# Query scaling moved into the projection, and the stick-breaking query split moved from VectorE to ScalarE and GpSimd

A Trainium2 kernel in raw Bass, reviewed for correctness before it was run.

## The reference

~~~python
import jax
import jax.numpy as jnp
from jax import lax
import numpy as np
D_MODEL = 1024
BATCH = 1
SEQ = 4096
DEPTH = 1
CHUNK = 64
HEAD_DIM = 64
SWA_HEADS = 6
SWA_KV_HEADS = 2
SWA_WINDOW = 128
SWA_WIN_CHUNKS = SWA_WINDOW // CHUNK
ROPE_THETA = 10000.0
MLSTM_HEADS = 4
MLSTM_HEAD_DIM = 96
MLSTM_CONV = 4
SB_HEADS = 4
SB_HEAD_DIM = 64
SB_BLOCK = 128
EPS = 1e-6
W_A = SWA_HEADS * HEAD_DIM
W_KV = SWA_KV_HEADS * HEAD_DIM
W_B = MLSTM_HEADS * MLSTM_HEAD_DIM
W_C = SB_HEADS * SB_HEAD_DIM
D_MIX = W_A + W_B + W_C
PROJ_SIZES = (W_A, W_KV, W_KV, W_A, W_B, W_B, W_B, MLSTM_HEADS, MLSTM_HEADS, W_B, W_B, W_C, W_C, W_C, W_C)
N_IN = sum(PROJ_SIZES)
kernel_name = 'hybrid_swa_mlstm_stickbreaking_block'
def _rmsnorm(x, g):
    xf = x.astype(jnp.float32)
    y = xf * lax.rsqrt(jnp.mean(xf * xf, axis=-1, keepdims=True) + EPS)
    return (y * g.astype(jnp.float32)).astype(x.dtype)
def _heads(t, n):
    B, S, W = t.shape
    return t.reshape(B, S, n, W // n).transpose(0, 2, 1, 3)
def _merge(t):
    B, H, S, d = t.shape
    return t.transpose(0, 2, 1, 3).reshape(B, S, H * d)
def _rope(t):
    S, d = t.shape[2], t.shape[3]
    inv = ROPE_THETA ** (-jnp.arange(0, d, 2, dtype=jnp.float32) / d)
    ang = jnp.arange(S, dtype=jnp.float32)[:, None] * inv[None, :]
    cos, sin = jnp.cos(ang), jnp.sin(ang)
    tf = t.astype(jnp.float32)
    t1, t2 = tf[..., : d // 2], tf[..., d // 2:]
    return jnp.concatenate([t1 * cos - t2 * sin, t2 * cos + t1 * sin], axis=-1).astype(t.dtype)
def _swa_attention(q, k, v, sinks):
    B, Hq, S, d = q.shape
    Hkv = k.shape[1]
    grp = Hq // Hkv
    nc = S // CHUNK
    K = SWA_WIN_CHUNKS * CHUNK
    qc = q.reshape(B, Hkv, grp, nc, CHUNK, d)
    def band(t):
        tc = t.reshape(B, Hkv, nc, CHUNK, d)
        prev = [jnp.pad(tc, ((0, 0), (0, 0), (w, 0), (0, 0), (0, 0)))[:, :, :nc]
                for w in range(SWA_WIN_CHUNKS - 1, 0, -1)]
        return jnp.concatenate(prev + [tc], axis=3)
    kb, vb = band(k), band(v)
    s = jnp.einsum('bhgcqd,bhckd->bhgcqk', qc, kb).astype(jnp.float32) * (d ** -0.5)
    offs = jnp.repeat(jnp.arange(SWA_WIN_CHUNKS - 1, -1, -1), CHUNK)
    valid = (jnp.arange(nc)[:, None] - offs[None, :]) >= 0
    s = jnp.where(valid[:, None, :], s, -1e30)
    sink = jnp.broadcast_to(sinks.astype(jnp.float32).reshape(1, Hkv, grp, 1, 1, 1), s.shape[:-1] + (1,))
    p = jax.nn.softmax(jnp.concatenate([s, sink], axis=-1), axis=-1)[..., :K]
    o = jnp.einsum('bhgcqk,bhckd->bhgcqd', p.astype(vb.dtype), vb)
    return o.reshape(B, Hq, S, d)
def _causal_dwconv(x, w, b):
    taps = w.shape[0]
    S = x.shape[1]
    xp = jnp.pad(x, ((0, 0), (taps - 1, 0), (0, 0)))
    out = b
    for j in range(taps):
        out = out + xp[:, j:j + S, :] * w[j]
    return out
def _mlstm(q, k, v, i_pre, f_pre):
    B, H, S, dh = q.shape
    nc = S // CHUNK
    L = CHUNK
    f32 = jnp.float32
    qc = q.astype(f32).reshape(B, H, nc, L, dh)
    kc = k.astype(f32).reshape(B, H, nc, L, dh) * (dh ** -0.5)
    vc = v.astype(f32).reshape(B, H, nc, L, dh)
    ig = i_pre.astype(f32).reshape(B, H, nc, L)
    logf = jax.nn.log_sigmoid(f_pre.astype(f32)).reshape(B, H, nc, L)
    bcum = jnp.cumsum(logf, axis=-1)
    causal = jnp.tril(jnp.ones((L, L), dtype=bool))
    dlog = jnp.where(causal, bcum[..., :, None] - bcum[..., None, :] + ig[..., None, :], -jnp.inf)
    g = bcum[..., -1]
    wlog = g[..., None] - bcum + ig
    m_loc = jnp.max(wlog, axis=-1)
    wexp = jnp.exp(wlog - m_loc[..., None])
    c_loc = jnp.einsum('bhcl,bhcld,bhcle->bhcde', wexp, kc, vc)
    n_loc = jnp.einsum('bhcl,bhcld->bhcd', wexp, kc)
    def step(carry, xs):
        c_st, n_st, m_st = carry
        g_c, ml_c, cl_c, nl_c = xs
        m_new = jnp.maximum(g_c + m_st, ml_c)
        a = jnp.exp(g_c + m_st - m_new)
        bb = jnp.exp(ml_c - m_new)
        c_new = a[..., None, None] * c_st + bb[..., None, None] * cl_c
        n_new = a[..., None] * n_st + bb[..., None] * nl_c
        return (c_new, n_new, m_new), (c_st, n_st, m_st)
    init = (jnp.zeros((B, H, dh, dh), f32), jnp.zeros((B, H, dh), f32), jnp.zeros((B, H), f32))
    xs = (jnp.moveaxis(g, 2, 0), jnp.moveaxis(m_loc, 2, 0), jnp.moveaxis(c_loc, 2, 0), jnp.moveaxis(n_loc, 2, 0))
    _, (c_prev, n_prev, m_prev) = lax.scan(step, init, xs)
    c_prev = jnp.moveaxis(c_prev, 0, 2)
    n_prev = jnp.moveaxis(n_prev, 0, 2)
    m_prev = jnp.moveaxis(m_prev, 0, 2)
    inter_log = bcum + m_prev[..., None]
    m_t = jnp.maximum(inter_log, jnp.max(dlog, axis=-1))
    w_inter = jnp.exp(inter_log - m_t)
    p = jnp.exp(dlog - m_t[..., None]) * jnp.einsum('bhctd,bhcsd->bhcts', qc, kc)
    num = w_inter[..., None] * jnp.einsum('bhctd,bhcde->bhcte', qc, c_prev) + jnp.einsum('bhcts,bhcse->bhcte', p, vc)
    nq = w_inter * jnp.einsum('bhctd,bhcd->bhct', qc, n_prev) + jnp.sum(p, axis=-1)
    denom = jnp.maximum(jnp.abs(nq), jnp.exp(-m_t))
    h = num / denom[..., None]
    return h.reshape(B, H, S, dh)
def _stick_breaking(q, k, v):
    B, H, S, d = q.shape
    nb = S // SB_BLOCK
    scale = d ** -0.5
    kf = k.astype(jnp.float32)
    vf = v.astype(jnp.float32)
    qb = q.astype(jnp.float32).reshape(B, H, nb, SB_BLOCK, d).transpose(2, 0, 1, 3, 4)
    key_pos = jnp.arange(S)
    def block(args):
        q_blk, blk = args
        z = jnp.einsum('bhqd,bhkd->bhqk', q_blk, kf) * scale
        q_pos = blk * SB_BLOCK + jnp.arange(SB_BLOCK)
        before = key_pos[None, :] < q_pos[:, None]
        u = jnp.where(before, jax.nn.log_sigmoid(-z), 0.0)
        rem = lax.cumsum(u, axis=3, reverse=True) - u
        a = jnp.where(before, jnp.exp(jax.nn.log_sigmoid(z) + rem), 0.0)
        return jnp.einsum('bhqk,bhkd->bhqd', a, vf)
    out = lax.map(block, (qb, jnp.arange(nb)))
    return out.transpose(1, 2, 0, 3, 4).reshape(B, H, S, d)
def _layer(x, norm_g, w_in, w_out, q_norm_g, k_norm_g, sinks, conv_w, conv_b, gate_b, mlstm_norm_g):
    h = _rmsnorm(x, norm_g)
    proj = h @ w_in
    idx = [int(i) for i in np.cumsum(PROJ_SIZES)[:-1]]
    (qa, ka, va, za, qm, km, vm, im, fm, om, zm, qs, ks, vs, zs) = jnp.split(proj, idx, axis=-1)
    q_a = _rope(_rmsnorm(_heads(qa, SWA_HEADS), q_norm_g))
    k_a = _rope(_rmsnorm(_heads(ka, SWA_KV_HEADS), k_norm_g))
    v_a = _heads(va, SWA_KV_HEADS)
    y_a = _merge(_swa_attention(q_a, k_a, v_a, sinks)) * jax.nn.silu(za)
    qk_m = jax.nn.silu(_causal_dwconv(jnp.concatenate([qm, km], axis=-1), conv_w, conv_b))
    q_m, k_m = jnp.split(qk_m, 2, axis=-1)
    i_pre = (im + gate_b[:MLSTM_HEADS]).transpose(0, 2, 1)
    f_pre = (fm + gate_b[MLSTM_HEADS:]).transpose(0, 2, 1)
    h_m = _mlstm(_heads(q_m, MLSTM_HEADS), _heads(k_m, MLSTM_HEADS), _heads(vm, MLSTM_HEADS), i_pre, f_pre)
    h_m = _rmsnorm(h_m, mlstm_norm_g[:, None, :])
    y_b = _merge(h_m).astype(x.dtype) * jax.nn.sigmoid(om) * jax.nn.silu(zm)
    o_c = _stick_breaking(_heads(qs, SB_HEADS), _heads(ks, SB_HEADS), _heads(vs, SB_HEADS))
    y_c = _merge(o_c).astype(x.dtype) * jax.nn.silu(zs)
    y = jnp.concatenate([y_a.astype(x.dtype), y_b, y_c], axis=-1)
    return x + y @ w_out
def setup_inputs(seed: int = 0) -> dict:
    key = jax.random.key(seed)
    ks = jax.random.split(key, 13)
    f32 = jnp.float32
    x = jax.random.normal(ks[0], (BATCH, SEQ, D_MODEL), f32)
    norm_g = 1.0 + 0.05 * jax.random.normal(ks[1], (DEPTH, D_MODEL), f32)
    w_in = jax.random.normal(ks[2], (DEPTH, D_MODEL, N_IN), f32) * (D_MODEL ** -0.5)
    w_out = jax.random.normal(ks[3], (DEPTH, D_MIX, D_MODEL), f32) * (D_MIX ** -0.5)
    q_norm_g = 1.0 + 0.05 * jax.random.normal(ks[4], (DEPTH, HEAD_DIM), f32)
    k_norm_g = 1.0 + 0.05 * jax.random.normal(ks[5], (DEPTH, HEAD_DIM), f32)
    sinks = 0.5 * jax.random.normal(ks[6], (DEPTH, SWA_HEADS), f32)
    conv_w = jax.random.normal(ks[7], (DEPTH, MLSTM_CONV, 2 * W_B), f32) * (MLSTM_CONV ** -0.5)
    conv_b = 0.01 * jax.random.normal(ks[8], (DEPTH, 2 * W_B), f32)
    i_bias = 0.1 * jax.random.normal(ks[9], (DEPTH, MLSTM_HEADS), f32)
    f_bias = jnp.linspace(3.0, 6.0, MLSTM_HEADS, dtype=f32)[None, :] + 0.1 * jax.random.normal(ks[10], (DEPTH, MLSTM_HEADS), f32)
    gate_b = jnp.concatenate([i_bias, f_bias], axis=-1)
    mlstm_norm_g = 1.0 + 0.05 * jax.random.normal(ks[11], (DEPTH, MLSTM_HEADS, MLSTM_HEAD_DIM), f32)
    return {'x': x, 'norm_g': norm_g, 'w_in': w_in, 'w_out': w_out, 'q_norm_g': q_norm_g,
            'k_norm_g': k_norm_g, 'sinks': sinks, 'conv_w': conv_w, 'conv_b': conv_b,
            'gate_b': gate_b, 'mlstm_norm_g': mlstm_norm_g}
def reference(x, norm_g, w_in, w_out, q_norm_g, k_norm_g, sinks, conv_w, conv_b, gate_b, mlstm_norm_g):
    for l in range(DEPTH):
        x = _layer(x, norm_g[l], w_in[l], w_out[l], q_norm_g[l], k_norm_g[l], sinks[l],
                   conv_w[l], conv_b[l], gate_b[l], mlstm_norm_g[l])
    return x
_drawn_inputs = setup_inputs
def setup_inputs(seed=0):
    import zlib
    import numpy as np
    out = dict(_drawn_inputs(seed))
    spreads = {}
    factors = {'q_norm_g': 8.0, 'k_norm_g': 8.0, 'sinks': 8.0, 'conv_b': 8.0, 'mlstm_norm_g': 5.997}
    for name, (base, spread) in spreads.items():
        noise = np.random.default_rng([zlib.crc32(name.encode()), seed]).standard_normal(out[name].shape)
        drawn = base * np.exp(spread * noise) if base else spread * noise
        out[name] = jnp.asarray(drawn.astype(out[name].dtype))
    for name, factor in factors.items():
        out[name] = (out[name] * factor).astype(out[name].dtype)
    return out
~~~

## The kernel before

This version passed the check below.

Parts that the change does not touch are left out, as marked.

~~~python
from contextlib import ExitStack
import numpy as np
import concourse.bass as bass
from concourse import mybir
ALU = mybir.AluOpType
ACT = mybir.ActivationFunctionType
AX = mybir.AxisListType
F32 = mybir.dt.float32
F32R = mybir.dt.float32r
BF16 = mybir.dt.bfloat16
P = 128
SEQ, D_MODEL = 4096, 1024
KC = D_MODEL // P
TILES = SEQ // P
GROUP = 512
GROUPS = SEQ // GROUP
HALF = SEQ // 2
HGROUPS = HALF // GROUP
HTILES = HALF // P
XT = 4
EPS = 1e-6
CHUNK = 64
HEAD = 64
SWA_HEADS, SWA_KV = 6, 2
ML_HEADS, ML_DIM = 4, 96
SB_HEADS = 4
TAPS = 4
HALO = TAPS - 1
SECTIONS = [
    (("silu", "silu"), 0, 4),
    (("conv", "conv"), 8, 3),
    (("sigmoid", "copy"), 14, 3),
    (("copy", "copy"), 20, 1),
    (("token", "token"), 22, 5),
]
BLOCKS = 32
CH_BLOCKS = 22
CONV_BLOCKS, TOK_BLOCKS = 6, 10
ZA, ZM, ZS, QM, KM = 0, 3, 6, 8, 11
OM, QS, KS, GATES = (14, 16, 18), (15, 17), (19, 20), 21
TVA, TVM, TVS = 512, 640, 1024
FUNC = {"silu": ACT.Silu, "sigmoid": ACT.Sigmoid, "copy": ACT.Copy, "conv": ACT.Copy, "token": ACT.Copy}
def project(nc, A):
    with ExitStack() as ctx:
        def sb(name, shape, dt=F32):
            return ctx.enter_context(nc.sbuf_tensor(name, shape, dt))
        def sem(name):
            return ctx.enter_context(nc.semaphore(name))
        h_hi = sb("h_hi", [P, KC, HALF], F32R)
        h_lo = sb("h_lo", [P, KC, HALF], F32R)
        squares = sb("squares", [P, D_MODEL], BF16)
        stat = [sb(f"stat{i}", [P, 3]) for i in range(XT)]
        w_raw = [sb(f"w_raw{b}", [P, KC, P]) for b in range(2)]
        w_hi = [sb(f"w_hi{b}", [P, KC, P], F32R) for b in range(2)]
        w_lo = [sb(f"w_lo{b}", [P, KC, P], F32R) for b in range(2)]
        out = [sb(f"out{b}", [P, HALO + HALF]) for b in range(2)]
        conv = sb("conv", [P, HALF])
# ... lines 58 to 65 left out
        acc = ctx.enter_context(nc.psum_tensor("acc", [P, HGROUPS, GROUP], F32))
        turned = ctx.enter_context(nc.psum_tensor("turned", [P, 4, GROUP], F32))
# ... lines 68 to 88 left out
        LEAD = 6
        def tiles(eng, step, lead=0, ahead=None):
            for i in range(lead):
                ahead(0, i)
# ... lines 93 to 102 left out
        with nc.Block() as block:
# ... lines 104 to 123 left out
            def _(act):
# ... lines 125 to 131 left out
                with act.Fori(0, 2) as h:
                    def root(r, i):
# ... lines 134 to 136 left out
                        act.wait_ge(sum_done, n + 1)
                        nc.scalar.activation(stat[i][:, 1:2], stat[i][:, 0:1], ACT.Sqrt, scale=1.0 / D_MODEL, bias=eps[:]).then_inc(root_done, 1)
                    def high(r, i):
                        n, b = number(h, r, i), i % 2
                        act.wait_ge(h_free, h + 1)
                        act.wait_ge(x_turned, n + (XT + 1))
                        nc.scalar.activation(h_hi[:, :, bass.ds((r * XT + i) * P, P)],
                                             turned[:, 2 * b:2 * b + 2, :].rearrange("p a (k c) -> p (a k) c", c=P), ACT.Copy).then_inc(hi_done, 1)
                    tiles(act, high, 2, root)
                    for kinds, first, pairs in SECTIONS:
                        with act.Fori(0, pairs) as j:
                            for b, kind in enumerate(kinds):
                                q = h * (BLOCKS // 2) + j + first // 2
                                n = q * 2 + b
                                act.wait_ge(stored[b], (q + 1) * 16)
                                for g in range(HGROUPS):
                                    act.wait_ge(summed, (n + 2) * HGROUPS + (g + 1))
                                    nc.scalar.activation(out[b][:, HALO + g * GROUP:HALO + (g + 1) * GROUP], acc[:, g, :], FUNC[kind]).then_inc(evacuated, 1)
                                if kind == "conv":
                                    c = h * CONV_BLOCKS + j * 2 + b
                                    act.wait_ge(conv_done, c + 1)
                                    nc.scalar.activation(out[b][:, HALO:], conv[:], ACT.Silu).then_inc(silu_done, 1)
                                    act.wait_ge(silu_done, c + 2)
                                elif kind == "token":
                                    act.wait_ge(tok_out, (h * TOK_BLOCKS + j * 2 + b + 1) * 4 + 4)
                                else:
                                    act.wait_ge(evacuated, (n + 1) * HGROUPS + 4)
                                if kind == "token":
                                    dst = A["tok"][bass.ds(h * HALF + CHUNK, HALF), bass.ds((j * 2 + b) * P, P)].rearrange("(i p) c -> p i c", p=P)
                                    act.dma_start(dst, out[b][:, HALO:].rearrange("p (i c) -> p i c", c=P)).then_inc(stored[b], 16)
                                else:
                                    dst = A["chan"][bass.ds((j * 2 + (first + b)) * P, P), bass.ds(h * HALF, HALF)]
                                    act.dma_start(dst, out[b][:, HALO:]).then_inc(stored[b], 16)
                for b in range(2):
                    act.wait_ge(stored[b], 16 * (BLOCKS + 1))
                act.wait_ge(pad_stored, 16)
            @block.gpsimd
            def _(pool):
                pool.sem_inc(raw_free, 2)
                pool.wait_ge(const_in, 80)
                with pool.Fori(0, BLOCKS) as j:
                    for b in range(2):
                        n = j * 2 + b
                        pool.wait_ge(w_in[b], (j + 1) * 16)
                        nc.gpsimd.tensor_tensor(w_raw[b][:], w_raw[b][:], ng[:].unsqueeze(2).to_broadcast([P, KC, P]), ALU.mult).then_inc(w_scaled, 1)
                        pool.wait_ge(w_scaled, n + 1)
                        pool.wait_ge(summed, (n + 1) * HGROUPS)
                        pool.sem_inc(pool_passed, 1)
                        nc.gpsimd.tensor_copy(w_hi[b][:], w_raw[b][:]).then_inc(w_hi_done, 1)
                        pool.wait_ge(w_hi_done, n + 1)
                        nc.gpsimd.tensor_tensor(w_lo[b][:], w_raw[b][:], w_hi[b][:].bitcast(F32), ALU.subtract).then_inc(w_ready, 1)
                        pool.wait_ge(w_ready, n + 1)
                        pool.sem_inc(raw_free, 1)
            @block.tensor
            def _(pe):
# ... lines 192 to 195 left out
                with pe.Fori(0, 2) as h:
# ... lines 197 to 217 left out
                    for g in range(HGROUPS):
                        pe.wait_ge(evacuated, h * (BLOCKS * HGROUPS) + (g + 1))
                        pe.wait_ge(h_ready, h * HTILES + ((g + 1) * (GROUP // P) + 2))
                        for i in range(XT):
                            multiply(0, g, range(i * KC // XT, (i + 1) * KC // XT))
# ... lines 223 to 225 left out
                    def whole(n, b):
                        pe.wait_ge(w_ready, n + 1)
                        for g in range(HGROUPS):
                            pe.wait_ge(evacuated, n * HGROUPS + (g + 1))
                            multiply(b, g, range(KC))
                    whole(h * BLOCKS + 1, 1)
                    for kinds, first, pairs in SECTIONS:
                        with pe.Fori(0 if first else 1, pairs) as j:
                            for b, kind in enumerate(kinds):
                                n = h * BLOCKS + j * 2 + (first + b)
                                whole(n, b)
                                if kind == "token":
                                    c = (h * TOK_BLOCKS + j * 2 + b) * 4
                                    for g in range(HGROUPS):
                                        pe.wait_ge(evacuated, n * HGROUPS + (g + 5))
                                        pe.wait_ge(tok_out, c + (g + 1))
                                        for i in range(4):
# ... lines 243 to 247 left out
            def _(dve):
# ... lines 249 to 254 left out
                with dve.Fori(0, 2) as h:
                    def scale(r, i):
                        n = number(h, r, i)
                        dve.wait_ge(root_done, n + 1)
                        nc.vector.reciprocal(stat[i][:, 2:3], stat[i][:, 1:2]).then_inc(inv_done, 1)
                        dve.wait_ge(inv_done, n + 1)
                        nc.vector.tensor_scalar(xt[i], xt[i], stat[i][:, 2:3], None, ALU.mult).then_inc(normed, 1)
                    def low(r, i):
                        n, b = number(h, r, i), i % 2
                        at = bass.ds((r * XT + i) * P, P)
                        dve.wait_ge(hi_done, n + 1)
                        nc.vector.tensor_tensor(h_lo[:, :, at], turned[:, 2 * b:2 * b + 2, :].rearrange("p a (k c) -> p (a k) c", c=P),
                                                h_hi[:, :, at].bitcast(F32), ALU.subtract).then_inc(h_ready, 1)
                    tiles(dve, low, 2, scale)
                    for kinds, first, pairs in SECTIONS:
                        if kinds[0] == "conv":
                            with dve.Fori(0, pairs) as j:
                                for b in range(2):
# ... lines 273 to 277 left out
                                    dve.sem_inc(dve_passed, 1)
                                    nc.vector.tensor_copy(out[b][:, 0:HALO], halo[:, bass.ds(blk, 1), :].rearrange("p a c -> p (a c)")).then_inc(halo_in, 1)
                                    dve.wait_ge(halo_in, c * 2 + 1)
                                    dve.wait_ge(evacuated, (n + 1) * HGROUPS + 4)
                                    dve.sem_inc(dve_passed, 1)
                                    nc.vector.tensor_copy(halo[:, bass.ds(blk, 1), :].rearrange("p a c -> p (a c)"), out[b][:, HALF:]).then_inc(halo_in, 1)
                                    dve.wait_ge(silu_done, c + 1)
                                    w = lambda tap: cw[:, bass.ds(blk, 1), tap:tap + 1].rearrange("p a c -> p (a c)")
                                    nc.vector.tensor_scalar(conv[:], out[b][:, 0:HALF], w(0), cb[:, bass.ds(blk, 1)], ALU.mult, ALU.add).then_inc(conv_step, 1)
                                    for tap in range(1, TAPS):
                                        dve.wait_ge(conv_step, c * (TAPS - 1) + tap)
                                        nc.vector.scalar_tensor_tensor(out=conv[:], in0=out[b][:, tap:tap + HALF], scalar=w(tap), in1=conv[:],
                                                                       op0=ALU.mult, op1=ALU.add).then_inc(conv_done if tap == TAPS - 1 else conv_step, 1)
                        if kinds[0] == "token":
                            with dve.Fori(0, pairs) as j:
                                for b in range(2):
                                    c = (h * TOK_BLOCKS + j * 2 + b) * 4
                                    for g in range(HGROUPS):
                                        dve.wait_ge(tok_turned, c + (g + 1))
                                        nc.vector.tensor_copy(out[b][:, HALO + g * GROUP:HALO + (g + 1) * GROUP], turned[:, g, :]).then_inc(tok_out, 1)
def gates(nc, A, cols, decay):
    H = ML_HEADS
    LOWEST = -3e38
    with ExitStack() as ctx:
        def sb(name, shape, dt=F32):
            return ctx.enter_context(nc.sbuf_tensor("gt_" + name, shape, dt))
        def ps(name, shape):
            return ctx.enter_context(nc.psum_tensor("gt_" + name, shape, F32))
        def sem(name):
            return ctx.enter_context(nc.semaphore("gt_" + name))
# ... lines 308 to 315 left out
        CARRY, M_LAST, M_PREV, DIFF = range(4)
        loaded, dve_step, act_step, pe_step, rows_out, cleared = (sem(n) for n in ("loaded", "dve_step", "act_step", "pe_step", "rows_out", "cleared"))
        flat = lambda at: row[:, at, :, :].rearrange("a h c -> a (h c)")
        with nc.Block() as block:
# ... lines 320 to 332 left out
            def _(act):
# ... lines 334 to 340 left out
                for at in range(4):
                    act.wait_ge(pe_step, 5 + at)
                    nc.scalar.activation(cols[:, :, at * H:(at + 1) * H], turned[:, at, 0:P].rearrange("p (h c) -> p c h", h=H), ACT.Exp if at else ACT.Copy).then_inc(act_step, 1)
                act.wait_ge(pe_step, 4)
                nc.scalar.activation(decay[:].rearrange("p h c -> p (h c)"), decay_ps[:], ACT.Exp).then_inc(act_step, 1)
# ... lines 346 to 360 left out
            def _(dve):
# ... lines 362 to 366 left out
                dve.wait_ge(dve_step, 1)
                nc.vector.tensor_scalar(clipped[:], f_pre[:], 40.0, None, ALU.min).then_inc(dve_step, 1)
                dve.wait_ge(act_step, 2)
                nc.vector.tensor_tensor(softplus[:], f_pre[:], clipped[:], ALU.max).then_inc(dve_step, 1)
                dve.wait_ge(cleared, 3)
                dve.wait_ge(dve_step, 3)
                nc.vector.tensor_tensor_scan(f_sum[:], ones[:], softplus[:], 0.0, ALU.mult, ALU.subtract).then_inc(dve_step, 1)
                dve.wait_ge(dve_step, 4)
                nc.vector.scalar_tensor_tensor(out=a[:], in0=i_pre[:], scalar=bias[:, 0:1], in1=f_sum[:], op0=ALU.add, op1=ALU.subtract).then_inc(dve_step, 1)
                dve.wait_ge(dve_step, 5)
                nc.vector.tensor_tensor_scan(a_max[:], zeros[:], a[:], LOWEST, ALU.add, ALU.max).then_inc(dve_step, 1)
# ... lines 378 to 385 left out
                dve.wait_ge(dve_step, 9)
                nc.vector.tensor_tensor(flat(DIFF), flat(M_PREV), flat(M_LAST), ALU.subtract).then_inc(dve_step, 1)
                dve.wait_ge(pe_step, 3)
                nc.vector.tensor_copy(last[:], last_ps[:]).then_inc(dve_step, 1)
# ... lines 390 to 397 left out
def local(nc, A, cols, decay):
    T = 4
    PEELED = 2
    ROUNDS = TILES // T
    W, HEADS8, HH = 512, SWA_HEADS + SWA_KV, HEAD // 2
    SC = HEAD ** -0.5
    H, D = ML_HEADS, ML_DIM
    E = D + 1
    MSC = float(D) ** -0.5
    with ExitStack() as ctx:
        def sb(name, shape, dt=F32):
            return ctx.enter_context(nc.sbuf_tensor(name, shape, dt))
        def ring(name, count, shape, dt=F32):
            return [sb(f"{name}{i}", shape, dt) for i in range(count)] * (T // count)
        def ps(name, shape):
            return ctx.enter_context(nc.psum_tensor(name, shape, F32))
        def sem(name):
            return ctx.enter_context(nc.semaphore("l_" + name))
# ... lines 416 to 442 left out
        MDEN, MRDEN, SS, RSTD = range(4)
# ... lines 444 to 487 left out
        W_LOADS = KC // 2 * 16
        with nc.Block() as block:
# ... lines 490 to 783 left out
            def _(dve):
# ... lines 785 to 789 left out
                dve.wait_ge(const_in, 96)
                nc.vector.tensor_scalar(neg_sink[:], sink[:], -1.0, None, ALU.mult).then_inc(neg_sink_done, 1)
                dve.wait_ge(neg_sink_done, 1)
                heads = lambda x: x[:].rearrange("p (h d) -> p h d", d=HEAD)
# ... lines 794 to 800 left out
                def step(r, t):
                    now, last, scores_of, output_of, first_half_of, second_half_of = (tile(r, t, lag) for lag in (0, 1, 2, 3, 5, 6))
                    for k in weights_of(r, t):
                        dve.wait_ge(w_hi_done, k + 1)
                        nc.vector.tensor_tensor(w_lo[:, k, :], x[k % 2][:], w_hi[:, k, :].bitcast(F32), ALU.subtract).then_inc(w_done, 1)
                    def col(n, at):
                        return cols[:, bass.ds(n, 1), at * H:(at + 1) * H].rearrange("p a c -> p (a c)")
# ... lines 808 to 825 left out
                    if scores_of:
# ... lines 827 to 829 left out
                        if isinstance(n, int) and n == 0:
                            at = s_ps[0:CHUNK, :, 0:384].rearrange("p j (m k) -> p j m k", k=P)[:, :, :, 0:CHUNK]
                            nc.vector.tensor_scalar(at, at, -1e30, None, ALU.add).then_inc(masked, 1)
                            dve.wait_ge(masked, 1)
                        nc.vector.tensor_reduce(w_small[b][:, MX, :].rearrange("p (j m) -> p j m", m=3), s_ps[:, :, 0:384].rearrange("p j (m k) -> p j m k", k=P),
                                                AX.X, ALU.max).then_inc(max_done, 1)
                        dve.wait_ge(max_done, n + 1)
                        nc.vector.scalar_tensor_tensor(out=w_small[b][:, NEG, :], in0=w_small[b][:, MX, :], scalar=-SC, in1=neg_sink[:], op0=ALU.mult, op1=ALU.min).then_inc(neg_done, 1)
                        dve.wait_ge(neg_done, n + 1)
                        nc.vector.tensor_tensor(w_small[b][:, ES, :], sink[:], w_small[b][:, NEG, :], ALU.add).then_inc(es_in, 1)
# ... lines 840 to 845 left out
                    if now:
                        n, _, s = now
                        b = s % 2
                        dve.wait_ge(w_rstd, n + 1)
                        nc.vector.tensor_tensor(heads(qk[s]), heads(qk[s]), norm[b][:, 1, :].unsqueeze(2).to_broadcast([P, HEADS8, HEAD]), ALU.mult).then_inc(normed, 1)
                    if last:
                        n, _, s = last
# ... lines 853 to 895 left out
                        dve.sem_inc(dve_passed, 1)
                        nc.vector.tensor_tensor(kw[:], ky_ps[:, :, 0:D], col(n, 3).unsqueeze(2).to_broadcast([P, H, D]), ALU.mult).then_inc(kw_done, 1)
                        dve.wait_ge(dexp, n + 1)
                        dve.wait_ge(m_scored, n + 1)
                        dve.wait_ge(num_mm, n + 1)
                        nc.vector.scalar_tensor_tensor(out=pt[b][:], in0=ms_ps[:], scalar=MSC, in1=arg[b][:], op0=ALU.mult, op1=ALU.mult).then_inc(p_done, 1)
                    if last:
                        n, _, s = last
                        b = s % 2
                        dve.wait_ge(m_rstd, n + 1)
                        dve.wait_ge(y_turned, n + 1)
                        nc.vector.tensor_tensor(hn[b][:].rearrange("p (h d) -> p h d", d=D), h_sb[b][:], m_small[b][:, RSTD, :].unsqueeze(2).to_broadcast([P, H, D]), ALU.mult).then_inc(hn_done, 1)
                stream(dve, step, 6)
def stick(nc, A):
    H = SB_HEADS
    SC = HEAD ** -0.5
    FULL, DIAG = (0, 0), ((384, 256), (128, 0))
    LOADS = 3
    LOG_TO = 44.0
    with ExitStack() as ctx:
        def sb(name, shape, dt=F32):
            return ctx.enter_context(nc.sbuf_tensor("s_" + name, shape, dt))
        def ps(name, shape):
            return ctx.enter_context(nc.psum_tensor("s_" + name, shape, F32))
        def sem(name):
            return ctx.enter_context(nc.semaphore("s_" + name))
        keys = sb("keys", [P, H, SEQ])
        values = sb("values", [P, TILES, H, HEAD])
        q_raw = sb("q_raw", [P, H, GROUP])
        q_st = sb("q_st", [P, H, GROUP], F32R)
        k_hi = [sb(f"k_hi{b}", [P, H, P], F32R) for b in range(2)]
# ... lines 927 to 941 left out
        NEG_TRI, TOTAL, TAKE, ZERO = 0, (1, 2), (3, 4), 5
# ... lines 943 to 966 left out
        def stream(eng, pair):
# ... lines 968 to 970 left out
            walk(eng, GROUPS - 1, pair)
        def unit(p, this, after, n):
            if n < 0:
                if isinstance(p, int) and p == 0:
# ... lines 975 to 979 left out
            return p * 8 + n, n % 4, n // 4 % 2, which[n // 4 % 2], which in DIAG
        def kept(position):
            if position == "first":
                return (2, 0, 1), (4, 1, 2), (6, 0, 3)
            return ((0, 1, 2), (2, 0, 3), (4, 1, 4), (6, 0, 5))[:3 if position == "last" else 4]
        with nc.Block() as block:
            @block.sync
            def _(sp):
                sp.sem_inc(stored, 32)
                def load_keys(g):
                    toks = bass.ds(g * GROUP, GROUP)
                    for half in range(2):
                        src = A["chan"][KS[0] * P:(KS[0] + 2) * P, toks].rearrange("(h p) t -> p h t", p=HEAD)
                        sp.dma_start(keys[half * HEAD:(half + 1) * HEAD, :, toks], src).then_inc(kv_in, 16)
                    src = A["tok"][bass.ds(g * GROUP + CHUNK, GROUP), TVS:TVS + 2 * P].rearrange("(t p) c -> p t c", p=P)
                    sp.dma_start(values[:, bass.ds(g * 4, 4), :, :].rearrange("p t h d -> p t (h d)"), src).then_inc(kv_in, 16)
                def load_queries(g):
                    for half in range(2):
                        for k in range(2):
                            src = A["chan"][QS[k] * P:(QS[k] + 1) * P, bass.ds(g * GROUP, GROUP)].rearrange("(h p) t -> p h t", p=HEAD)
                            sp.dma_start(q_raw[half * HEAD:(half + 1) * HEAD, 2 * k:2 * k + 2, :], src).then_inc(q_in, 16)
                def group(g, final):
                    toks = bass.ds(g * GROUP, GROUP)
                    if not final:
                        sp.wait_ge(kv_in, (g + 1) * (16 * LOADS))
                        load_keys(g + 1)
                        sp.wait_ge(q_done, g * 4 + 4)
                        load_queries(g + 1)
                    sp.wait_ge(y_done, g * 2 + 2)
# ... lines 1009 to 1023 left out
            def _(pool):
                def stage_keys(n, blk, b):
                    pool.wait_ge(z_done, n * 4 + 4)
                    src = keys[:, :, bass.ds(blk * P, P)]
                    pool.sem_inc(pool_passed, 1)
                    nc.gpsimd.tensor_copy(k_hi[b][:], src).then_inc(k_hi_done, 1)
                    pool.wait_ge(k_hi_done, n + 1)
                    pool.sem_inc(pool_passed, 1)
                    nc.gpsimd.tensor_tensor(k_lo[b][:], src, k_hi[b][:].bitcast(F32), ALU.subtract).then_inc(k_staged, 1)
                def stage_values(n, blk, b):
                    pool.wait_ge(av_done, n * 4 + 4)
                    src = values[:, bass.ds(blk, 1), :, :].rearrange("p a h d -> p (a h) d")
                    pool.sem_inc(pool_passed, 1)
                    nc.gpsimd.tensor_copy(v_st[b][:], src).then_inc(v_staged, 1)
                def pair(g, p, carries, blk, this, after, position):
                    stage_keys(p * 2 + 1, blk - 1, 1)
                    stage_values(p * 2, blk, 0)
                    if position != "last":
                        stage_keys(p * 2 + 2, blk - 2, 0)
                    elif after is not None:
                        pool.wait_ge(kv_in, (g + 2) * (16 * LOADS))
                        stage_keys(p * 2 + 2, g * 4 + 7, 0)
                    stage_values(p * 2 + 1, blk - 1, 1)
                pool.wait_ge(kv_in, 16 * LOADS)
                stage_keys(0, 3, 0)
                stream(pool, pair)
            @block.scalar
            def _(act):
                act.preload_act_table_set("natural_log_exp_and_others")
                act.sem_inc(weighed, 4)
                act.wait_ge(const_in, 64)
                nc.scalar.activation(rounded[:], raw[:], ACT.Copy).then_inc(rounded_done, 1)
                def pair(g, p, carries, blk, this, after, position):
                    u = lambda n: unit(p, this, after, n)
                    def exp(u):
                        if u:
                            n, h, _, c, _ = u
                            act.wait_ge(z_done, n + 9)
                            nc.scalar.activation(e[h][:, c:], z_ps[:, h, c:], ACT.Exp).then_inc(exped, 1)
                    def log(u):
                        if u:
                            n, h, _, c, _ = u
                            act.wait_ge(exped, n + 1)
                            nc.scalar.activation(e[h][:, c:], e[h][:, c:], ACT.Ln, bias=1.0).then_inc(logged, 1)
                    def weigh(u):
                        if u:
                            n, h, _, c, _ = u
                            act.wait_ge(summed, n + 5)
                            act.wait_ge(av_done, n + 5)
                            nc.scalar.activation(a[h][:, c:], z_ps[:, h, c:], ACT.Exp).then_inc(weighed, 1)
                    if isinstance(p, int) and p == 0:
                        exp(u(0))
                        log(u(0))
                        exp(u(1))
                    for s in range(8):
                        for at, k, count in kept(position):
                            if at == s:
                                act.wait_ge(totalled, carries + count)
                                nc.scalar.activation(carry[k][:], c_ps[0:HEAD, k, :], ACT.Copy).then_inc(c_hi_done, 1)
                        log(u(s + 1))
                        weigh(u(s - 1))
                        exp(u(s + 2))
                    if after is None:
                        weigh(u(7))
                stream(act, pair)
            @block.tensor
            def _(pe):
                pe.sem_inc(z_done, 8)
                pe.sem_inc(av_done, 8)
                pe.sem_inc(summed, 4)
                pe.wait_ge(rounded_done, 1)
                zeros = lambda bank: nc.tensor.matmul(bank, rounded[:, ZERO, :], rounded[:, 0:4, :].rearrange("p a b -> p (a b)"), start=True, stop=True)
                def pair(g, p, carries, blk, this, after, position):
                    u = lambda n: unit(p, this, after, n)
                    def z(u, which, new_queries):
                        if u:
                            n, h, b, c, _ = u
                            if new_queries is not None:
                                pe.wait_ge(q_done, new_queries * 4 + (h + 1))
                            pe.wait_ge(k_staged, p * 2 + (which // 4 + 1))
                            pe.wait_ge(weighed, n + 1)
                            nc.tensor.matmul(z_ps[:, h, c:], k_hi[b][:, h, :], q_st[:, h, c:], start=True, stop=False)
                            nc.tensor.matmul(z_ps[:, h, c:], k_lo[b][:, h, :], q_st[:, h, c:], start=False, stop=True).then_inc(z_done, 1)
                    def output(u, which):
                        if u:
                            n, h, b, c, _ = u
                            pe.wait_ge(v_staged, p * 2 + (which // 4 + 1))
                            pe.wait_ge(weighed, n + 5)
                            rows = slice(h % 2 * HEAD, (h % 2 + 1) * HEAD)
# ... lines 1113 to 1116 left out
                    for s in range(8):
# ... lines 1118 to 1131 left out
                        if some_before:
                            pe.wait_ge(c_done, carries + (2 * b + k + (1 if position != "first" else -1)))
                            c1 = c + P if diagonal else c
                            nc.tensor.matmul(z_ps[:, h, c1:], rounded[0:HEAD, TAKE[h % 2], :], carry[k][:, c1:], start=False, stop=True, skip_group_check=True)
# ... lines 1136 to 1139 left out
                                mm.then_inc(totalled, 1)
                        nc.tensor.matmul(z_ps[:, h, c:], rounded[:, NEG_TRI, :], sp_hi[h][:, c:], start=False, stop=False, skip_group_check=True)
                        mm = nc.tensor.matmul(z_ps[:, h, c:], rounded[:, NEG_TRI, :], sp_lo[h][:, c:], start=False, stop=True, skip_group_check=True)
                        if diagonal:
                            mm = nc.tensor.matmul(z_ps[:, h, c:c + P], ident[:], hidden[:], start=False, stop=True, skip_group_check=True)
                        mm.then_inc(summed, 1)
                        output(u(s - 2), s - 2)
                    if after is None:
                        output(u(6), 6)
                        output(u(7), 7)
                stream(pe, pair)
            @block.vector
            def _(dve):
                dve.sem_inc(y_done, 2)
                dve.wait_ge(const_in, 64)
                upper = slice(HEAD, P)
                def split_queries(g, h):
                    nc.vector.tensor_scalar(q_st[:, h, :], q_raw[:, h, :], SC, None, ALU.mult).then_inc(q_hi_done, 1)
                    dve.wait_ge(q_hi_done, g * 4 + (h + 1))
                    nc.vector.scalar_tensor_tensor(out=q_st[upper, h, :], in0=q_raw[upper, h, :], scalar=SC, in1=q_st[upper, h, :].bitcast(F32), op0=ALU.mult, op1=ALU.subtract).then_inc(q_done, 1)
                def gate(k, groups):
                    dve.wait_ge(zs_in, groups * 32)
                    dve.wait_ge(stored, groups * 32)
                    nc.vector.tensor_tensor(y[:, k, :], o_ps[:, k, :], zs[:, k, :], ALU.mult).then_inc(y_done, 1)
                def pair(g, p, carries, blk, this, after, position):
                    u = lambda n: unit(p, this, after, n)
                    def softplus(u, which):
                        if u:
                            n, h, b, c, diagonal = u
                            dve.wait_ge(logged, n + 1)
                            mm = nc.vector.scalar_tensor_tensor(out=sp_[h][:, c:], in0=e[h][:, c:], scalar=LOG_TO, in1=z_ps[:, h, c:], op0=ALU.min, op1=ALU.max)
                            if diagonal:
                                mm.then_inc(masked, 1)
                                dve.wait_ge(masked, g * 16 + (which + (1 if position == "first" else 9)))
                                mm = nc.vector.tensor_tensor(sp_[h][:, c:c + P], sp_[h][:, c:c + P], before[:], ALU.mult)
                            mm.then_inc(sp_done, 1)
                    def round_sp(u):
                        if u:
                            n, h, _, c, _ = u
                            dve.wait_ge(sp_done, n + 1)
                            dve.wait_ge(summed, n + 1)
                            nc.vector.tensor_copy(sp_hi[h][:, c:], sp_[h][:, c:]).then_inc(hi_done, 1)
                    def rest_of_sp(u):
                        if u:
                            n, h, _, c, _ = u
                            dve.wait_ge(hi_done, n + 1)
                            nc.vector.tensor_tensor(sp_lo[h][:, c:], sp_[h][:, c:], sp_hi[h][:, c:].bitcast(F32), ALU.subtract).then_inc(lo_done, 1)
                    if isinstance(p, int) and p == 0:
                        dve.wait_ge(q_in, 64)
                        for h in range(H):
                            split_queries(0, h)
                        softplus(u(0), 0)
                        round_sp(u(0))
                        rest_of_sp(u(0))
                    for s in range(8):
                        for at, k, count in kept(position):
                            if at == s:
                                dve.wait_ge(c_hi_done, carries + count)
                                nc.vector.tensor_tensor(carry[k][32:HEAD, :], c_ps[32:HEAD, k, :], carry[k][32:HEAD, :].bitcast(F32), ALU.subtract).then_inc(c_done, 1)
                        softplus(u(s + 1), s + 1)
                        round_sp(u(s + 1))
                        rest_of_sp(u(s + 1))
                        if position == "first" and s in (1, 3) and not (isinstance(g, int) and g == 0):
                            dve.wait_ge(av_done, p * 8 + (6 if s == 1 else 8))
                            gate(s // 2, g)
                        if position == "last" and after is not None and 3 <= s < 7:
                            if s == 3:
                                dve.wait_ge(q_in, g * 64 + 128)
                            dve.wait_ge(z_done, p * 8 + (s + 10))
                            split_queries(g + 1, s - 3)
                    if after is None:
                        dve.wait_ge(av_done, (p + 2) * 8)
                        for k in range(2):
                            gate(k, GROUPS)
                stream(dve, pair)
def ranges(*parts):
    return np.concatenate([np.arange(a, b) for a, b in parts])
PAIRED = [h * HEAD for h in (0, 3, 1, 4, 2, 5)]
def layout():
    heads = lambda base: ranges(*((base + c, base + c + HEAD) for c in PAIRED))
    qa, ka, va, za, qm, km, vm, gates, om, zm, qs, ks, vs, zs = 0, 384, 512, 640, 1024, 1408, 1792, 2176, 2184, 2568, 2952, 3208, 3464, 3720
    om_b, qs_b, ks_b = (lambda i, base=base: ranges((base + i * P, base + (i + 1) * P)) for base in (om, qs, ks))
    return np.concatenate([
        heads(za), ranges((zm, zm + 384)), ranges((zs, zs + 256)),
        ranges((qm, qm + 768)),
# ... lines 1225 to 1234 left out
def host_arrays(x, norm_g, w_in, w_out, q_norm_g, k_norm_g, sinks, conv_w, conv_b, gate_b, mlstm_norm_g):
# ... lines 1236 to 1242 left out
    return {
# ... lines 1244 to 1255 left out
        "qk_norm_g": np.broadcast_to(np.concatenate([np.tile(q_norm_g[0], SWA_HEADS), np.tile(k_norm_g[0], SWA_KV)]), (P, 512)),
# ... lines 1257 to 1261 left out
def build(nc, A):
    for name, shape in (("chan", (CH_BLOCKS * P, SEQ)), ("tok", (CHUNK + SEQ, TOK_BLOCKS * P)), ("y_stick", (2 * P, SEQ)),
                        ("rows", (2 * ML_HEADS, SEQ))):
        A[name] = nc.dram_tensor(name, shape, F32).ap()
    project(nc, A)
    stick(nc, A)
    with nc.sbuf_tensor("gate_cols", [P, TILES, 4 * ML_HEADS], F32) as cols, nc.sbuf_tensor("tile_decay", [P, ML_HEADS, TILES], F32) as decay:
        gates(nc, A, cols, decay)
        local(nc, A, cols, decay)
def kernel(**inputs):
# ... lines 1272 to 1275 left out
    A = {k[3:]: nc.dram_tensor(k, v.shape, F32, kind="ExternalInput").ap() for k, v in arrays.items()}
    A["out"] = nc.dram_tensor("out", (SEQ, D_MODEL), F32, kind="ExternalOutput").ap()
# ... lines 1278 to 1281 left out
~~~

## The change

The stick-breaking phase is meant to take work off VectorE. The factor HEAD ** -0.5 is applied when ScalarE evacuates the two query blocks of the projection, so the stored queries arrive already scaled. ScalarE then rounds each head's queries to float32r for all 128 partitions. GpSimd replaces the upper 64 partitions with the remainder, between its key and value staging jobs, and VectorE keeps only the softplus, carry and gate work.

~~~diff
--- before.py
+++ after.py
@@ -28,9 +28,10 @@
 HALO = TAPS - 1
 SECTIONS = [
     (("silu", "silu"), 0, 4),
     (("conv", "conv"), 8, 3),
-    (("sigmoid", "copy"), 14, 3),
+    (("sigmoid", "scale"), 14, 2),
+    (("sigmoid", "copy"), 18, 1),
     (("copy", "copy"), 20, 1),
     (("token", "token"), 22, 5),
 ]
 BLOCKS = 32
@@ -38,9 +39,9 @@
 CONV_BLOCKS, TOK_BLOCKS = 6, 10
 ZA, ZM, ZS, QM, KM = 0, 3, 6, 8, 11
 OM, QS, KS, GATES = (14, 16, 18), (15, 17), (19, 20), 21
 TVA, TVM, TVS = 512, 640, 1024
-FUNC = {"silu": ACT.Silu, "sigmoid": ACT.Sigmoid, "copy": ACT.Copy, "conv": ACT.Copy, "token": ACT.Copy}
+FUNC = {"silu": ACT.Silu, "sigmoid": ACT.Sigmoid}
 def project(nc, A):
     with ExitStack() as ctx:
         def sb(name, shape, dt=F32):
             return ctx.enter_context(nc.sbuf_tensor(name, shape, dt))
@@ -150,9 +151,10 @@
                                 n = q * 2 + b
                                 act.wait_ge(stored[b], (q + 1) * 16)
                                 for g in range(HGROUPS):
                                     act.wait_ge(summed, (n + 2) * HGROUPS + (g + 1))
-                                    nc.scalar.activation(out[b][:, HALO + g * GROUP:HALO + (g + 1) * GROUP], acc[:, g, :], FUNC[kind]).then_inc(evacuated, 1)
+                                    nc.scalar.activation(out[b][:, HALO + g * GROUP:HALO + (g + 1) * GROUP], acc[:, g, :], FUNC.get(kind, ACT.Copy),
+                                                         scale=HEAD ** -0.5 if kind == "scale" else 1.0).then_inc(evacuated, 1)
                                 if kind == "conv":
                                     c = h * CONV_BLOCKS + j * 2 + b
                                     act.wait_ge(conv_done, c + 1)
                                     nc.scalar.activation(out[b][:, HALO:], conv[:], ACT.Silu).then_inc(silu_done, 1)
@@ -907,9 +909,8 @@
                         nc.vector.tensor_tensor(hn[b][:].rearrange("p (h d) -> p h d", d=D), h_sb[b][:], m_small[b][:, RSTD, :].unsqueeze(2).to_broadcast([P, H, D]), ALU.mult).then_inc(hn_done, 1)
                 stream(dve, step, 6)
 def stick(nc, A):
     H = SB_HEADS
-    SC = HEAD ** -0.5
     FULL, DIAG = (0, 0), ((384, 256), (128, 0))
     LOADS = 3
     LOG_TO = 44.0
     with ExitStack() as ctx:
@@ -1043,17 +1044,32 @@
                     elif after is not None:
                         pool.wait_ge(kv_in, (g + 2) * (16 * LOADS))
                         stage_keys(p * 2 + 2, g * 4 + 7, 0)
                     stage_values(p * 2 + 1, blk - 1, 1)
+                    if position == "last" and after is not None:
+                        rest_of_queries(g + 1, p * 2 + 3, p * 2 + 2)
+                def rest_of_queries(g, keys_staged, values_staged):
+                    upper = slice(HEAD, P)
+                    pool.wait_ge(k_staged, keys_staged)
+                    if values_staged is not None:
+                        pool.wait_ge(v_staged, values_staged)
+                    for h in range(H):
+                        pool.wait_ge(q_hi_done, g * H + (h + 1))
+                        pool.sem_inc(pool_passed, 1)
+                        nc.gpsimd.tensor_tensor(q_st[upper, h, :], q_raw[upper, h, :], q_st[upper, h, :].bitcast(F32), ALU.subtract).then_inc(q_done, 1)
+                    pool.wait_ge(q_done, (g + 1) * H)
                 pool.wait_ge(kv_in, 16 * LOADS)
                 stage_keys(0, 3, 0)
+                rest_of_queries(0, 1, None)
                 stream(pool, pair)
             @block.scalar
             def _(act):
                 act.preload_act_table_set("natural_log_exp_and_others")
                 act.sem_inc(weighed, 4)
                 act.wait_ge(const_in, 64)
                 nc.scalar.activation(rounded[:], raw[:], ACT.Copy).then_inc(rounded_done, 1)
+                def round_queries(h):
+                    nc.scalar.activation(q_st[:, h, :], q_raw[:, h, :], ACT.Copy).then_inc(q_hi_done, 1)
                 def pair(g, p, carries, blk, this, after, position):
                     u = lambda n: unit(p, this, after, n)
                     def exp(u):
                         if u:
@@ -1071,8 +1087,11 @@
                             act.wait_ge(summed, n + 5)
                             act.wait_ge(av_done, n + 5)
                             nc.scalar.activation(a[h][:, c:], z_ps[:, h, c:], ACT.Exp).then_inc(weighed, 1)
                     if isinstance(p, int) and p == 0:
+                        act.wait_ge(q_in, 64)
+                        for h in range(H):
+                            round_queries(h)
                         exp(u(0))
                         log(u(0))
                         exp(u(1))
                     for s in range(8):
@@ -1082,8 +1101,13 @@
                                 nc.scalar.activation(carry[k][:], c_ps[0:HEAD, k, :], ACT.Copy).then_inc(c_hi_done, 1)
                         log(u(s + 1))
                         weigh(u(s - 1))
                         exp(u(s + 2))
+                        if position == "last" and after is not None and 3 <= s < 7:
+                            if s == 3:
+                                act.wait_ge(q_in, g * 64 + 128)
+                            act.wait_ge(z_done, p * 8 + (s + 10))
+                            round_queries(s - 3)
                     if after is None:
                         weigh(u(7))
                 stream(act, pair)
             @block.tensor
@@ -1151,13 +1175,8 @@
             @block.vector
             def _(dve):
                 dve.sem_inc(y_done, 2)
                 dve.wait_ge(const_in, 64)
-                upper = slice(HEAD, P)
-                def split_queries(g, h):
-                    nc.vector.tensor_scalar(q_st[:, h, :], q_raw[:, h, :], SC, None, ALU.mult).then_inc(q_hi_done, 1)
-                    dve.wait_ge(q_hi_done, g * 4 + (h + 1))
-                    nc.vector.scalar_tensor_tensor(out=q_st[upper, h, :], in0=q_raw[upper, h, :], scalar=SC, in1=q_st[upper, h, :].bitcast(F32), op0=ALU.mult, op1=ALU.subtract).then_inc(q_done, 1)
                 def gate(k, groups):
                     dve.wait_ge(zs_in, groups * 32)
                     dve.wait_ge(stored, groups * 32)
                     nc.vector.tensor_tensor(y[:, k, :], o_ps[:, k, :], zs[:, k, :], ALU.mult).then_inc(y_done, 1)
@@ -1184,11 +1203,8 @@
                             n, h, _, c, _ = u
                             dve.wait_ge(hi_done, n + 1)
                             nc.vector.tensor_tensor(sp_lo[h][:, c:], sp_[h][:, c:], sp_hi[h][:, c:].bitcast(F32), ALU.subtract).then_inc(lo_done, 1)
                     if isinstance(p, int) and p == 0:
-                        dve.wait_ge(q_in, 64)
-                        for h in range(H):
-                            split_queries(0, h)
                         softplus(u(0), 0)
                         round_sp(u(0))
                         rest_of_sp(u(0))
                     for s in range(8):
@@ -1201,13 +1217,8 @@
                         rest_of_sp(u(s + 1))
                         if position == "first" and s in (1, 3) and not (isinstance(g, int) and g == 0):
                             dve.wait_ge(av_done, p * 8 + (6 if s == 1 else 8))
                             gate(s // 2, g)
-                        if position == "last" and after is not None and 3 <= s < 7:
-                            if s == 3:
-                                dve.wait_ge(q_in, g * 64 + 128)
-                            dve.wait_ge(z_done, p * 8 + (s + 10))
-                            split_queries(g + 1, s - 3)
                     if after is None:
                         dve.wait_ge(av_done, (p + 2) * 8)
                         for k in range(2):
                             gate(k, GROUPS)
~~~

## The check

The check is the build for the chip, then a run in the instruction-level simulator with its race detector on. The run must end, and the outputs must be finite and agree with the reference within bounds. The ways it can end:

A. it passes
B. a data race: two accesses to the same memory (SBUF, PSUM or DRAM) that nothing orders, a PSUM bank conflict among them
C. a semaphore race: a wait that different increments can meet, or an increment or clear that is not ordered with a wait and can change what the wait sees
D. deadlock or hang: instructions wait on each other for ever, whether the build finds the cycle, the simulator stops, or the run times out
E. NaN or inf turns up in an output or on the way
F. wrong values: finite, but they differ from the reference by more than the check allows
G. a read of memory that was never written or still holds another tile's data, or an access out of bounds
H. the build refuses the kernel: no space, an operand or instruction that the hardware rules do not allow, or a check of the builder such as low-precision accumulation
I. the chip stops the program with an error

## The review, before the run

**Projection sections.** The old entry covered blocks 14 to 19. The new pair covers 14 to 17 as `("sigmoid", "scale")` and 18 to 19 as `("sigmoid", "copy")`.
- `QS` is (15, 17), so exactly the query blocks are scaled. `KS[0]` = 19 and `OM[2]` = 18 are not.
- `q = h * 16 + j + first // 2` gives 7, 8, then 9, and the copy section follows at 10. No block is skipped or repeated.
- `"scale"` takes the `else` branch, which waits `evacuated` before the store.
- VectorE and TensorE branch only on "conv" and "token".
- A one-trip loop already existed for block 20.

**Numerics.** The factor is 0.125, a power of two. Scaling earlier and then rounding gives the same high and low parts as before. The Trainium skill's page "ScalarE: Activation LUTs" gives ACTIVATE as func(scale·in + bias), so Copy with an immediate scale is ordinary. ScalarE already writes float32r with Copy in `rounded`. GpSimd already does a float32r subtract for `k_lo`.

**q_raw.** SP writes it; ScalarE and GpSimd read it.
- ScalarE waits `q_in` for 64 and then `g * 64 + 128`, with four loads of 16 per group.
- GpSimd follows through `q_hi_done`.
- SP reloads after `q_done >= g*4+4`. That implies all four subtracts and, through `q_hi_done`, all four roundings.

**q_st.** ScalarE writes all partitions of a head, GpSimd rewrites 64 to 127, and TensorE reads.
- GpSimd waits `q_hi_done >= g*H+(h+1)`, and TensorE waits `q_done >= new_queries*4+(h+1)`.
- The overwrite by the next group waits `z_done >= p*8+(s+10)`. At s=3 that is p*8+13. Less the 8 given at start, five units of the pair are done, so unit 4 (the last reader of head 0) has finished. At s=6 it is eight units, which covers head 3.
- GpSimd's old write precedes ScalarE's new write through `q_done`, TensorE and `z_done`.

**Counts.** Each group adds four to `q_hi_done` and four to `q_done`; seven handovers plus the prologue make 32 each. The closing wait `(g + 1) * H` is 4 in the prologue and (g+2)*4 after a handover, both exact. In the last pair, staging p*2+2 brings `k_staged` to p*2+3. Staging values p*2+1 brings `v_staged` to p*2+2. Those are the arguments passed.

**GpSimd completion order.** The subtract covers only half the partitions. The skill's "GPSIMD Engine Reference" says consecutive Pool instructions are no barrier between cores. The code waits for `k_staged` and `v_staged` before the half-width work and for `q_done` after it. The four subtracts share one partition range. Nothing full-width overlaps them.

**Deadlock.** This is the least trusted place: GpSimd now blocks in its queue until ScalarE's step 6.
- ScalarE step 6 runs `exp(u(8))` before rounding head 3. That needs z of the next group's head 0.
- That z needs `q_done` for head 0 and `k_staged` p*2+3. Head 0 was rounded at step 3, and the keys were staged before `rest_of_queries`.
- Step 7 needs head 1, rounded at step 4.
- GpSimd reaches the split after z unit 3, the previous pair's outputs and `kv_in`. None of these needs the new queries.
- Its next job, keys 2p+3, waits `z_done` p*8+16. Those keys are first needed by unit 12, after head 3 is rounded.
- SP issues the next queries in its own group without waiting on the last pair.
- In the prologue, GpSimd stages keys 0 and then waits for ScalarE, which waits only for loads. No cycle appears.

**VectorE after removal.** Softplus is ordered by `logged`, which follows z and exp. Nothing left on VectorE reads `q_st` or `q_raw`, and the carry and gate waits are unchanged.

**Operands.** The subtract's output and both inputs start at partition 64, and it is elementwise in place. `SC` has no remaining visible use in `stick`.

Chances: A 89%, B 2%, C 3%, D 2%, E 0.5%, F 1%, G 0.5%, H 1.5%, I 0.5%.

Forecast: A.

## The result

The version passed the check.

## Which parts matter

Each of these was run through the same check:

- the change without its part at lines 911 to 1049 (from `SC = HEAD ** -0.5`) of the kernel before: deadlocked ("DeadlockException: Deadlock detected! / simulate(): machine quiescent with 13 timeline(s) still parked — deadlock: /   core 0 I-12091: parked on SemWait { wait: SyncWait { sync_type: semaphore, id: 140, ant_name: Some("s_q_done"), wait_mode: sem_ge_reg, wait_value: None, wait_reg: Some("SP_tmp_3477") }, receive_overhead_ns: 0 }")
- the change without its part at lines 1086 to 1159 (from `if after is None:`) of the kernel before: deadlocked ("DeadlockException: Deadlock detected! / simulate(): machine quiescent with 9 timeline(s) still parked — deadlock: /   core 0 I-3512: parked on SemWait { wait: SyncWait { sync_type: semaphore, id: 159, ant_name: Some("s_y_done"), wait_mode: sem_ge_reg, wait_value: None, wait_reg: Some("SP_tmp_3509") }, receive_overhead_ns: 0 }")

## Why

**What the two runs decide.** The work is now a chain: ScalarE raises `q_hi_done`, GpSimd raises `q_done`, and TensorE and SP wait on `q_done`. Each run removes one producer and the kernel hangs.

- Without lines 911 to 1049, `rest_of_queries` is gone. VectorE no longer splits queries either, so nothing increments `q_done`. SP's first group issues `load_keys(1)` and then reaches `sp.wait_ge(q_done, g * 4 + 4)`, which needs 4. The tool text names `s_q_done`.
- Without lines 1086 to 1159, ScalarE still rounds four heads in the prologue, so `q_hi_done` stops at 4. The restored `split_queries` has no caller. After group 0's last value staging, GpSimd reaches `pool.wait_ge(q_hi_done, g * H + (h + 1))`, with g=1 and h=0, and needs 5. `q_done` stays at 4, and TensorE needs 5 for the next group's first unit. SP is reported on `s_y_done`; by the printed code, VectorE stops at the next group's softplus, before `gate`.

**Why the full chain does not hang.** In the last pair, ScalarE's step s runs `exp(u(s + 2))` and then, for s from 3 to 6, rounds head s-3. Head h is therefore rounded at step 3+h and first needed by the exponential of unit 8+h at step 6+h (for heads 2 and 3 that is step 0 or 1 of the next pair). The rounding comes three steps earlier in code order. GpSimd stages keys p*2+2 before it enters `rest_of_queries`, so TensorE has both inputs for unit 8. Keys p*2+3 come later and serve units 12 to 15. Calling `rest_of_queries` before the staging of keys p*2+2, with the same `keys_staged` argument, would make GpSimd wait for its own later increment (not run).

**Reuse of `q_st`.** The last reader of head h in a group is unit 4+h. The wait `act.wait_ge(z_done, p * 8 + (s + 10))` at s=3+h, less the initial 8, counts p*8+5+h units, which is exact. The preceding `exp(u(s + 2))` already waited for p*8+s+11, one more. So this wait cannot block, and a slightly smaller number there would be hidden.

**Reuse of `q_raw`.** SP reloads only after all four remainders, and each remainder waited for its rounding.

**Counts.** The prologue and seven handovers give 32 increments of each semaphore. The arguments `p * 2 + 3` and `p * 2 + 2` equal the values reached by the staging issued just before.

**Numbers.** HEAD ** -0.5 is 0.125. Scaling by it is exact away from underflow, so the order of scaling and rounding does not matter. `QS` is blocks 15 and 17, and the split section scales those alone. Leaving 14 to 19 as one "scale" section would also have scaled block 19, which holds keys (not run).

**Not settled.** No run removes only the closing `pool.wait_ge(q_done, (g + 1) * H)` or only the waits on `k_staged` and `v_staged`, so whether they are needed is not shown. The scaling part alone was not run. No timing is shown.

## On a chip

No run on a chip is shown. The skill's "GPSIMD Engine Reference" says each Pool core starts its next instruction without waiting for the others, and names as the hazard a Pool instruction that reads partitions a different core wrote in the preceding one. The half-width subtract reads what ScalarE and the DMA wrote, so that page does not show that the explicit waits around it are needed. Whether ScalarE's float32r rounding of `q_st` has the same bits there as in simulation is shown by nothing here.

## The review in hindsight

The forecast was right. The deciding step was the deadlock trace: it placed the rounding of heads 0 and 1 before ScalarE's waits at steps 6 and 7, and put GpSimd's staging of the next keys before its blocking wait. The two runs confirm that this chain is what the kernel hangs on when a producer is missing.

One passage is less sharp than it could be. The review presents `z_done >= p*8+(s+10)` as what protects `q_st`. It did not notice that `exp(u(s + 2))`, just before it in the same step, already waits for one more. The conclusion stands, and the guard is doubled.

"Nothing full-width overlaps them" was derived from the waits printed in `rest_of_queries`, and the pass agrees, but no run tested it.

## What to carry to other kernels

When work moves between engines, list for each semaphore who still increments it, in the prologue and at every handover: the two runs here hung as soon as one producer was missing. Then place each new blocking wait in its engine's own code order and check that what it waits for is produced without that engine's later instructions. On GpSimd, consecutive instructions do not hold the cores together, so look for a wait wherever a Pool instruction reads partitions that a different core wrote in the preceding Pool instruction.
